# A change to a kernel

A Trainium2 kernel in Tile. Each change is traced through the code before it is run; then its result is given, and at the end why.

## The inputs

From the reference program:

~~~python
D_MODEL = 1024
BATCH = 1
SEQ = 512
DEPTH = 2
N_A_LAYERS = DEPTH // 2
N_B_LAYERS = DEPTH - N_A_LAYERS
PLE_DIM = 256
SSM_DIM = D_MODEL
SSM_GROUP_DIM = 16
SSM_GROUPS = SSM_DIM // SSM_GROUP_DIM
SSM_STATE = 64
SSM_CHUNK = 128
N_HEADS = 8
HEAD_DIM = 64
Q_BLOCK = 128
REL_BUCKETS = 32
REL_MAX_EXACT = REL_BUCKETS // 2
REL_MAX_DIST = 128
D_FF = 2816
CONV_WIDTH = 3
NEG_INF = -1e30
EPS = 1e-6
kernel_name = "yoco_s5_diffattn_convffn_hybrid"
~~~

The reference program's inputs, by name, type and shape:

~~~text
x: float32 [1, 512, 1024]
p: float32 [2, 1, 512, 256]
ssm_norm: float32 [1, 1024]
ssm_w_in: float32 [1, 1024, 1024]
ssm_log_dt: float32 [1, 64]
ssm_lambda_re: float32 [1, 64, 64]
ssm_lambda_im: float32 [1, 64, 64]
ssm_b_re: float32 [1, 64, 64, 16]
ssm_b_im: float32 [1, 64, 64, 16]
ssm_c_re: float32 [1, 64, 16, 64]
ssm_c_im: float32 [1, 64, 16, 64]
ssm_d: float32 [1, 1024]
ssm_w_glu: float32 [1, 1024, 2048]
kv_norm: float32 [1024]
kv_w: float32 [1024, 2048]
k_norm: float32 [64]
attn_norm: float32 [1, 1024]
attn_w_q: float32 [1, 1024, 1024]
q_norm: float32 [1, 64]
lambda_q1: float32 [1, 64]
lambda_k1: float32 [1, 64]
lambda_q2: float32 [1, 64]
lambda_k2: float32 [1, 64]
subln: float32 [1, 128]
attn_w_o: float32 [1, 1024, 1024]
rel_bias: float32 [32, 8]
ffn_norm: float32 [2, 1024]
ffn_w_up: float32 [2, 1024, 5632]
ffn_conv_w: float32 [2, 3, 5632]
ffn_conv_b: float32 [2, 5632]
ffn_w_down: float32 [2, 2816, 1024]
ple_norm: float32 [2, 1024]
ple_w_gate: float32 [2, 1024, 1024]
ple_w_proj: float32 [2, 256, 1024]
~~~

## The kernel

This version passes the check below.

~~~python
import math
from contextlib import ExitStack
import numpy as np
import concourse.bass as bass
import concourse.tile as tile
from concourse import mybir
from concourse.masks import make_identity
F32 = mybir.dt.float32
F32R = mybir.dt.float32r
BF16 = mybir.dt.bfloat16
AF = mybir.ActivationFunctionType
ALU = mybir.AluOpType
AX = mybir.AxisListType
PSUM = bass.MemoryType.PSUM
P = 128
D = 1024
T = 512
NT = T // P
KD = D // P
DFF = 2816
NF = DFF // P
PLE = 256
EPS = 1e-6
NH = 8
SSM_GROUPS = 64
HD = 64
REL = 32
NEG_INF = -1e30
BANKS = {"mm": 2, "sc": 2, "aux": 2, "tp": 2}
LAM_INIT = 0.8 - 0.6 * math.exp(-0.3)
def two_pi_parts():
    a = math.floor(2 * math.pi * 2 ** 9) / 2 ** 9
    b = math.floor((2 * math.pi - a) * 2 ** 21) / 2 ** 21
    return a, b, 2 * math.pi - a - b
MAGIC = 1.5 * 2.0 ** 23
TWO_PI = two_pi_parts()
LN2 = (math.floor(math.log(2.0) * 2 ** 14) / 2 ** 14, math.log(2.0) - math.floor(math.log(2.0) * 2 ** 14) / 2 ** 14)
PI_LOW = float(np.nextafter(np.float32(math.pi), np.float32(0)))
TURN = float(np.nextafter(np.float32(2 * math.pi), np.float32(0)))
class Trunk:
    def __init__(self, ctx, tc, io):
        self.tc, self.nc, self.io = tc, tc.nc, io
        nc = self.nc
        pool = lambda name, **k: ctx.enter_context(tc.tile_pool(name=name, **k))
        self.cpool = pool("const", bufs=1)
        self.wpool = pool("weights", bufs=6)
        self.npool = pool("norm", bufs=2)
        self.psum = pool("psum", bufs=1, space=PSUM)
        self.ident = self.cpool.tile([P, P], F32, name="ident")
        make_identity(nc, self.ident)
        self.flip = self.cpool.tile([P, P], F32, name="flip")
        self.mhalf = self.cpool.tile([P, 16], F32, name="mhalf")
        nc.vector.memset(self.mhalf, -0.5)
        self.xall = self.cpool.tile([P, NT, D], F32, name="x")
        self.x = [self.xall[:, t, :] for t in range(NT)]
        self.junk = self.cpool.tile([P, D], BF16, name="junk")
        self.hTh = self.cpool.tile([P, KD, T], F32R, name="hTh")
        self.hTl = self.cpool.tile([P, KD, T], F32R, name="hTl")
        self.cw = self.cpool.tile([P, 2 * NF, 4], F32, name="cw")
        self.neglam = self.cpool.tile([P, 1], F32, name="neglam")
        self.qgain = self.cpool.tile([P, 1], F32, name="qgain")
        self.gains = self.cpool.tile([P, 4, KD], F32, name="gains")
        self.nw = self.nb = 0
        self.later = []
    def bank(self, name, tag=None):
        if tag is None:
            tag = ("mm", "sc")[self.nb % 2]
            self.nb += 1
        return self.psum.tile([P, 512], F32, tag=tag, name=name, bufs=BANKS[tag])
    def stage(self, src):
        st = self.wpool.tile([P, 1024], F32, tag="wst", name=f"wst{self.nw}", bufs=5)
        self.nw += 1
        self.nc.sync.dma_start(st, src)
        return st
    def weight(self, src, g=None):
        return self.split(self.stage(src), g)
    def split(self, st, g=None):
        nc = self.nc
        hi = self.wpool.tile([P, 1024], F32R, tag="whi", name=f"hi_{st.name}")
        lo = self.wpool.tile([P, 1024], F32R, tag="wlo", name=f"lo_{st.name}")
        if g is None:
            nc.scalar.copy(hi, st)
            nc.vector.tensor_tensor(lo, st, hi.bitcast(F32), ALU.subtract)
            return hi, lo
        for k in range(2):
            c = slice(512 * k, 512 * k + 512)
            nc.scalar.activation(hi[:, c], st[:, c], AF.Copy, scale=g[:, k:k + 1])
            nc.vector.scalar_tensor_tensor(lo[:, c], st[:, c], g[:, k:k + 1], hi[:, c].bitcast(F32),
                                           ALU.mult, ALU.subtract)
        return hi, lo
    def weights(self, src, g=None):
        return [self.weight(src[k], None if g is None else g[:, 2 * k:2 * k + 2]) for k in range(KD // 2)]
    def mm3(self, out, lhs, rhs, start, stop):
        nc = self.nc
        (ah, al), (bh, bl) = lhs, rhs
        nc.tensor.matmul(out, ah, bh, start=start, stop=False)
        nc.tensor.matmul(out, ah, bl, start=False, stop=False)
        nc.tensor.matmul(out, al, bh, start=False, stop=stop)
    def norm(self, nm):
        nc = self.nc
        g = self.npool.tile([P, D], F32, tag="gain", name=f"g_{nm}")
        nc.sync.dma_start(g, self.io[nm].broadcast_to([P, D]))
        def step(t):
            rs = self.npool.tile([P, 1], F32, tag="rs", name=f"rs_{nm}{t}", bufs=4)
            nc.gpsimd.tensor_tensor(rs, self.mean_square(t, nm), self.mhalf[:, 0:1], ALU.pow)
            xn = self.npool.tile([P, D], F32, tag="xn", name=f"xn_{nm}{t}")
            nc.vector.scalar_tensor_tensor(xn, self.x[t], rs[:, 0:1], g, ALU.mult, ALU.mult)
            for c in range(2):
                self.turn(xn, t, c, nm)
        return step
    def mean_square(self, t, nm, on_dve=False):
        nc = self.nc
        ss = self.npool.tile([P, 1], F32, tag="ss", name=f"ss_{nm}{t}", bufs=4)
        if on_dve:
            nc.vector.tensor_tensor_reduce(self.junk, self.x[t], self.x[t], 1.0, 0.0, ALU.mult, ALU.add, ss)
        else:
            nc.scalar.activation(self.junk, self.x[t], AF.Square, accum_out=ss)
        ms = self.npool.tile([P, 1], F32, tag="ms", name=f"ms_{nm}{t}", bufs=4)
        nc.vector.tensor_scalar(ms, ss, 1.0 / D, EPS, ALU.mult, ALU.add)
        return ms
    def turn(self, x, t, c, nm, tag="tp"):
        ps = self.bank(f"tp_{nm}{t}_{c}", tag)
        for j in range(4):
            k = 4 * c + j
            self.nc.tensor.transpose(ps[:, j * P:(j + 1) * P], x[:, k * P:(k + 1) * P], self.ident)
        self.split_hT(ps, 4 * c, t)
    def split_hT(self, ps, k, t):
        oh = self.hTh[:, k:k + 4, t * P:(t + 1) * P]
        ol = self.hTl[:, k:k + 4, t * P:(t + 1) * P]
        src = ps.rearrange("p (k t) -> p k t", k=4)
        self.nc.scalar.copy(oh, src)
        self.nc.vector.tensor_tensor(ol, src, oh.bitcast(F32), ALU.subtract)
    def load_conv(self, i):
        self.nc.sync.dma_start(self.cw, self.io["conv"][i])
    def ffn(self, i, nxt, order=(0, 1), before=None, after=None):
        nc, tc, io = self.nc, self.tc, self.io
        with ExitStack() as ctx:
            fp = ctx.enter_context(tc.tile_pool(name=f"ffn{i}", bufs=2))
            inter = {}
            for a, b in ((0, 12), (12, NF)):
                fs = range(a, b)
                if a == 0:
                    fs = range(2, b)
                    w = [self.up_weights(i, f) for f in range(2)]
                    ps = [self.up_banks(i, f) for f in range(2)]
                    for hf in order:
                        for f in range(2):
                            self.up(ps[f], w[f], slice(hf * 256, hf * 256 + 256))
                    for f in range(2):
                        inter[f] = self.conv_gate(i, f, fp, ps[f])
                for f in fs:
                    if a == 0 and f == b - 4 and before:
                        before()
                    w = self.up_weights(i, f)
                    ps = self.up_banks(i, f)
                    self.up(ps, w, slice(0, T))
                    inter[f] = self.conv_gate(i, f, fp, ps)
                for nb in range(2):
                    last = b == NF and nb == 1
                    n = nxt() if last else None
                    w = [self.weight(io["w_down"][i, nb, k // 2]) for k in range(a, b, 2)]
                    wk = lambda k: [p.rearrange("p (k n) -> p k n", k=2)[:, k % 2, :] for p in w[(k - a) // 2]]
                    po = [self.bank(f"dn{i}_{a}_{nb}_{t}") for t in range(NT)]
                    mid = a + 6 if last else b
                    def down(k, t):
                        self.mm3(po[t], [z[:, t * P:(t + 1) * P] for z in inter[k]], wk(k), k == a, k == b - 1)
                    for k in range(a, mid):
                        for t in range(NT):
                            down(k, t)
                    for t in range(NT):
                        for k in range(mid, b):
                            down(k, t)
                        if last and t:
                            n(t - 1)
                        self.add_x(t, nb, po[t])
                    if last:
                        n(NT - 1)
                    if a == 0 and nb == 0 and after:
                        after()
            return n
    def up_weights(self, i, f):
        return [self.weight(self.io["w_up"][i, f, c]) for c in range(2)]
    def up_banks(self, i, f):
        return [self.bank(f"up{i}_{f}_{s}") for s in range(2)]
    def up(self, ps, w, c):
        for s in range(2):
            for k in range(KD):
                wk = [z.rearrange("p (k s n) -> p k s n", k=4, s=2)[:, k % 4, s, :] for z in w[k // 4]]
                self.mm3(ps[s][:, c], wk, (self.hTh[:, k, c], self.hTl[:, k, c]), k == 0, k == KD - 1)
    def conv_gate(self, i, f, fp, ps):
        nc = self.nc
        acc = []
        for s in range(2):
            n = f + s * NF
            c = fp.tile([P, T], F32, tag=f"acc{s}", name=f"acc{i}_{f}_{s}")
            nc.scalar.activation(c, ps[s], AF.Identity, bias=self.cw[:, n, 3:4], scale=self.cw[:, n, 2:3])
            nc.vector.scalar_tensor_tensor(c[:, 1:], ps[s][:, :T - 1], self.cw[:, n, 1:2], c[:, 1:], ALU.mult, ALU.add)
            nc.vector.scalar_tensor_tensor(c[:, 2:], ps[s][:, :T - 2], self.cw[:, n, 0:1], c[:, 2:], ALU.mult, ALU.add)
            acc.append(c)
        nc.scalar.activation(acc[0], acc[0], AF.Gelu_apprx_tanh)
        nc.vector.tensor_tensor(acc[1], acc[0], acc[1], ALU.mult)
        ih = fp.tile([P, T], F32R, tag="ih", name=f"ih{i}_{f}", bufs=14)
        il = fp.tile([P, T], F32R, tag="il", name=f"il{i}_{f}", bufs=14)
        nc.scalar.copy(ih, acc[1])
        nc.vector.tensor_tensor(il, acc[1], ih.bitcast(F32), ALU.subtract)
        return ih, il
    def ple(self, i, me, nxt):
        nc, tc, io = self.nc, self.tc, self.io
        with ExitStack() as ctx:
            pp = ctx.enter_context(tc.tile_pool(name=f"ple{i}", bufs=2))
            pT = self.weight(io["pT"][i])
            pk = lambda k, t: [z.rearrange("p (k t) -> p k t", k=2)[:, k, t * P:(t + 1) * P] for z in pT]
            for nb in range(2):
                n = nxt() if nb else None
                wp = self.weight(io["w_proj"][i, nb, 0])
                wpk = lambda k: [z.rearrange("p (k n) -> p k n", k=2)[:, k, :] for z in wp]
                w = self.weights(io["w_gate"][i, nb], self.gains[:, 2 + i])
                pg = [self.bank(f"pg{i}_{nb}_{t}") for t in range(NT)]
                if nb:
                    for t in range(NT):
                        self.project_k(pg[t], w, t, 0, KD // 2)
                for t in range(NT):
                    pr = self.bank(f"pr{i}_{nb}_{t}", "aux")
                    for k in range(2):
                        self.mm3(pr, pk(k, t), wpk(k), k == 0, k == 1)
                    self.project_k(pg[t], w, t, KD // 2 if nb else 0, KD)
                    if nb and t:
                        n(t - 1)
                    s = pp.tile([P, 512], F32, tag="sg", name=f"sg{i}_{nb}_{t}")
                    nc.scalar.activation(s, pg[t], AF.Sigmoid, scale=me.rs[:, t:t + 1])
                    nc.vector.tensor_tensor(s, pr, s, ALU.mult)
                    self.add_x(t, nb, s)
            n(NT - 1)
            return n
    def ssm_load(self, sp):
        nc, io = self.nc, self.io
        xk = io["x"].rearrange("t p d -> (t p) d").rearrange("(k j) d -> k j d", j=4)
        par = sp.tile([P, 292], F32, name="s5", bufs=1)
        st = []
        for j in range(4):
            nc.sync.dma_start(self.x[j], xk[:, j, :])
            if j == 0:
                nc.sync.dma_start(par, io["s5"])
            st.append(self.stage(io["w_in"][0, j]))
        self.gssm, self.maskS, self.dskip = par[:, :8], par[:, 8:10], par[:, 10:42]
        self.lr, self.li, self.grid, self.dsrc = par[:, 42:74], par[:, 74:106], par[:, 106:130], par[:SSM_GROUPS, 130:]
        self.arena = [self.wpool.tile([P, D], F32, tag="wst", name=f"arena{n}", bufs=5) for n in range(2)]
        return st
    def ssm_dt(self, sp):
        nc, V = self.nc, self.nc.vector
        dsrc = self.dsrc
        self.halfpi = sp.tile([P, 1], F32, name="halfpi", bufs=1)
        V.memset(self.halfpi, math.pi / 2)
        V.memset(dsrc[:, 161:162], math.e)
        nc.gpsimd.tensor_tensor(dsrc[:, 160:161], dsrc[:, 161:162], dsrc[:, 160:161], ALU.pow)
        V.tensor_scalar(dsrc[:, 128:160], dsrc[:, 128:160], dsrc[:, 160:161], None, ALU.mult)
        dps = self.bank("dt", "sc")
        nc.tensor.matmul(dps[:, :32], dsrc[:, :128], dsrc[:, 128:160], start=True, stop=True)
        self.dt = self.arena[1][:, 64:96]
        V.tensor_copy(self.dt, dps[:, :32])
    def ssm_params(self, sp):
        nc, io = self.nc, self.io
        n = [0, 0]
        arena, arena2 = self.arena
        def tl(shape=None):
            if shape is None:
                n[1] += 1
                if n[1] > 32:
                    return arena2[:, 888 + 32 * (n[1] - 33):888 + 32 * (n[1] - 32)]
                return arena[:, 32 * (n[1] - 1):32 * n[1]]
            n[0] += 1
            return sp.tile(list(shape), F32, name=f"sp{n[0]}", bufs=1)
        V, A_, S_, M_ = nc.vector, ALU.add, ALU.subtract, ALU.mult
        def tt(a, b, op, o=None):
            o = tl() if o is None else o
            V.tensor_tensor(o, a, b, op)
            return o
        def ts(a, s1, op0, s2=None, op1=None, o=None):
            o = tl() if o is None else o
            if op1 is None:
                V.tensor_scalar(o, a, s1, None, op0)
            else:
                V.tensor_scalar(o, a, s1, s2, op0, op1)
            return o
        lr, li, grid = self.lr, self.li, self.grid
        halfpi, dt = self.halfpi, self.dt
        mag = self.exp(tt(lr, dt, M_), tl, sp.tile([P, 32], mybir.dt.int32, name="sp_int", bufs=1))
        th = tt(li, dt, M_)
        t = tl()
        turns = ts(th, 1.0 / (2 * math.pi), M_, MAGIC, A_, t)
        V.tensor_scalar(turns, turns, MAGIC, None, S_)
        r = th
        for cst in TWO_PI:
            o = tl()
            V.scalar_tensor_tensor(o, turns, -cst, r, M_, A_)
            r = o
        r = ts(r, PI_LOW, ALU.min, -PI_LOW, ALU.max)
        sn, cs, ab = tl(), tl(), tl()
        nc.scalar.activation(ab, r, AF.Abs)
        nc.scalar.activation(sn, r, AF.Sin)
        nc.scalar.activation(cs, ab, AF.Sin, bias=halfpi[:, 0:1], scale=-1.0)
        oc = tl((P, 2, 32, 4))
        pw = lambda i: (oc[:, 0, :, i - 1], oc[:, 1, :, i - 1])
        cm = [tl() for _ in range(4)]
        def cmul(a, b, o):
            for t, x, y in zip(cm, (a[0], a[1], a[0], a[1]), (b[0], b[1], b[1], b[0])):
                tt(x, y, M_, t)
            tt(cm[0], cm[1], S_, o[0])
            tt(cm[2], cm[3], A_, o[1])
        tt(mag, cs, M_, pw(1)[0])
        tt(mag, sn, M_, pw(1)[1])
        cmul(pw(1), pw(1), pw(2))
        cmul(pw(2), pw(1), pw(3))
        cmul(pw(2), pw(2), pw(4))
        m2 = tt(mag, mag, M_)
        self.mag4 = tt(m2, m2, M_, tl((P, 32)))
        den = tt(tt(lr, lr, M_), tt(li, li, M_), A_)
        rden = tl()
        V.reciprocal(rden, den)
        wc = tl((P, 2, 32, 4))
        f = (wc[:, 0, :, 3], wc[:, 1, :, 3])
        am1 = ts(pw(1)[0], -1.0, A_)
        ai = pw(1)[1]
        tt(tt(tt(am1, lr, M_), tt(ai, li, M_), A_), rden, M_, f[0])
        tt(tt(tt(ai, lr, M_), tt(am1, li, M_), S_), rden, M_, f[1])
        for j in range(3):
            cmul(f, pw(3 - j), (wc[:, 0, :, j], wc[:, 1, :, j]))
        self.wc, self.oc = wc, oc
        ph = ts(r, 2.0 / math.pi, M_)
        q = ts(ph, MAGIC, A_, MAGIC, S_)
        ph = tt(ph, q, S_)
        hi = tl()
        V.tensor_copy(hi.bitcast(F32R), ph)
        lo = tt(ph, hi, S_)
        fr = tl((P, 32, 24))
        big = [P, 32, 24]
        g3 = grid.rearrange("p (o n) -> p o n", o=1).broadcast_to(big)
        bc = lambda z: z.rearrange("p (n o) -> p n o", o=1).broadcast_to(big)
        V.tensor_tensor(fr, g3, bc(hi), M_)
        rn = arena2[:, 120:888].rearrange("p (q n) -> p q n", q=32)
        V.tensor_scalar(rn, fr, MAGIC, MAGIC, A_, S_)
        V.tensor_tensor(fr, fr, rn, S_)
        V.tensor_tensor(rn, g3, bc(lo), M_)
        V.tensor_tensor(fr, fr, rn, A_)
        self.frac = fr
        self.toep = [sp.tile([P, 512], F32, name=f"toep{n}", bufs=1) for n in range(2)]
        for t in self.toep:
            nc.gpsimd.memset(t, 0.0)
        self.decay = [sp.tile([P, 512], F32, name=f"decay{n}", bufs=1) for n in range(2)]
        self.first = tl((P, P))
        nc.gpsimd.memset(self.first, 1.0)
        nc.gpsimd.memset(self.first[:, 0:1], 0.0)
        self.magic = tl((P, 1))
        nc.gpsimd.memset(self.magic, MAGIC)
    def exp(self, x, tl, itile):
        V, A_, S_, M_ = self.nc.vector, ALU.add, ALU.subtract, ALU.mult
        n, r, p = tl(), tl(), tl()
        V.tensor_scalar(x, x, 88.0, -87.0, ALU.min, ALU.max)
        V.tensor_scalar(n, x, 1.0 / math.log(2.0), MAGIC, M_, A_)
        V.tensor_scalar(n, n, MAGIC, None, S_)
        V.scalar_tensor_tensor(r, n, -LN2[0], x, M_, A_)
        V.scalar_tensor_tensor(r, n, -LN2[1], r, M_, A_)
        V.tensor_scalar(p, r, 1.0 / 5040, 1.0 / 720, M_, A_)
        V.tensor_tensor(p, p, r, M_)
        for c in (1.0 / 120, 1.0 / 24, 1.0 / 6, 0.5, 1.0):
            V.scalar_tensor_tensor(p, p, c, r, A_, M_)
        V.tensor_scalar(n, n, 127.0, 2.0 ** 23, A_, M_)
        V.tensor_copy(itile, n)
        V.scalar_tensor_tensor(p, p, 1.0, itile.bitcast(F32), A_, M_)
        return p
    def ssm_tables(self, sp, b):
        nc = self.nc
        fr = self.frac[:, 4 * b:4 * b + 4, :]
        sh = [P, 4, 8, 16]
        s = sp.tile([P, 512], F32, tag="ang", name=f"ang{b}", bufs=1)
        v = s.rearrange("p (q a b) -> p q a b", q=4, a=8)
        a = fr[:, :, :8].rearrange("p q (a o) -> p q a o", o=1).broadcast_to(sh)
        c = fr[:, :, 8:].rearrange("p q (o b) -> p q o b", o=1).broadcast_to(sh)
        nc.vector.tensor_tensor(v, a, c, ALU.add)
        r = sp.tile([P, 512], F32, tag="rnd", name=f"rnd{b}", bufs=1)
        nc.scalar.activation(r, s, AF.Identity, bias=self.magic[:, 0:1])
        nc.vector.scalar_tensor_tensor(s, r, MAGIC, s, ALU.subtract, ALU.subtract)
        sn = sp.tile([P, 512], F32, tag="sin", name=f"sin{b}", bufs=2)
        cs = sp.tile([P, 512], F32, tag="cos", name=f"cos{b}", bufs=2)
        dk = self.decay[b % 2]
        for q in range(4):
            c = slice(q * P, (q + 1) * P)
            nc.scalar.activation(dk[:, c], self.first, AF.Copy, scale=self.mag4[:, 4 * b + q:4 * b + q + 1])
        nc.scalar.activation(sn, s, AF.Sin, scale=-TURN)
        nc.scalar.activation(r, s, AF.Abs)
        nc.scalar.activation(cs, r, AF.Sin, bias=self.halfpi[:, 0:1], scale=-TURN)
        return cs, sn, dk
    def cprod(self, sp, coef, mat, b, nm, conj):
        V, n = self.nc.vector, 4
        sh = [P, 4, n, 16]
        o = sp.tile([P, 2, 4, n, 16], F32, tag=f"{nm}c", name=f"{nm}c{b}", bufs=1)
        k = [coef[:, r, 4 * b:4 * b + 4, :].rearrange("p q (n o) -> p q n o", o=1).broadcast_to(sh) for r in range(2)]
        m = [mat[:, r].rearrange("p q (o c) -> p q o c", o=1).broadcast_to(sh) for r in range(2)]
        t = sp.tile([P, 4, n, 16], F32, tag=f"{nm}t", name=f"{nm}t{b}", bufs=1)
        V.tensor_tensor(o[:, 0], k[0], m[0], ALU.mult)
        V.tensor_tensor(t, k[1], m[1], ALU.mult)
        V.tensor_tensor(o[:, 0], o[:, 0], t, ALU.subtract)
        t = sp.tile([P, 4, n, 16], F32, tag=f"{nm}t", name=f"{nm}t2_{b}", bufs=1)
        V.tensor_tensor(o[:, 1], k[0], m[1], ALU.mult)
        V.tensor_tensor(t, k[1], m[0], ALU.mult)
        if conj:
            V.scalar_tensor_tensor(o[:, 1], o[:, 1], -1.0, t, ALU.mult, ALU.subtract)
        else:
            V.tensor_tensor(o[:, 1], o[:, 1], t, ALU.add)
        return o
    def pad(self, dst, src):
        for g in range(2):
            self.nc.scalar.activation(dst[:, :, :, g, :], src, AF.Copy, scale=self.maskS[:, g:g + 1])
    def ssm_coefs(self, sp, b):
        bc = sp.tile([P, 2, 2, 4, 16], F32, tag="bc", name=f"bc{b}", bufs=2)
        self.nc.sync.dma_start(bc, self.io["s5_bc"][b])
        return bc, self.cprod(sp, self.wc, bc[:, 0], b, "w", True), self.cprod(sp, self.oc, bc[:, 1], b, "o", False)
    def ssm_prep(self, sp, b, coefs):
        nc = self.nc
        bc, wc, oc = coefs
        wp = sp.tile([P, 8, 4, 2, 16], F32, tag="wp", name=f"wp{b}", bufs=1)
        self.pad(wp, wc.rearrange("p r q n c -> p (r q) n c"))
        op = sp.tile([P, 8, 5, 2, 16], F32, tag="op", name=f"op{b}", bufs=2)
        self.pad(op[:, :, 1:], oc.rearrange("p r q n c -> p (r q) n c"))
        self.pad(op[:, :, 0:1], bc[:, 1].rearrange("p r q (o c) -> p (r q) o c", o=1))
        op = op.rearrange("p (r q) n g c -> p r q (n g c)", r=2)
        wp = wp.rearrange("p (r q) n g c -> p r q (n g c)", r=2)
        ctrl = sp.tile([P, 2, 512], F32, tag="ctrl", name=f"ctrl{b}", bufs=2)
        for r in range(2):
            ps = self.bank(f"ct{b}_{r}", "tp")
            for q in range(4):
                nc.tensor.transpose(ps[:, q * P:(q + 1) * P], wp[:, r, q, :], self.ident)
            nc.scalar.copy(ctrl[:, r, :], ps)
        return ctrl, wp, op
    def ssm_toep(self, sp, b, wp, op):
        nc = self.nc
        ps = self.bank(f"toep{b}", "tp")
        for q in range(4):
            for r in range(2):
                nc.tensor.matmul(ps[:32, q * P:(q + 1) * P], wp[:, r, q, 96:128], op[:, r, q, 0:128],
                                 start=(r == 0), stop=(r == 1))
        toep = self.toep[b % 2]
        tv = toep.rearrange("p (q n) -> p q n", q=4)
        pv = ps.rearrange("p (q n) -> p q n", q=4)
        dm = sp.tile([32, 4, 32], F32, tag="dm", name=f"dm{b}", bufs=1)
        nc.gpsimd.tensor_tensor(dm, self.ident[:32, :32].rearrange("p (o c) -> p o c", o=1).broadcast_to([32, 4, 32]),
                                self.dskip[:32, 4 * b:4 * b + 4].rearrange("p (q o) -> p q o", o=1).broadcast_to([32, 4, 32]),
                                ALU.mult)
        nc.scalar.copy(tv[:32, :, 32:], pv[:32, :, 32:])
        nc.vector.tensor_tensor(tv[:32, :, :32], pv[:32, :, :32], dm, ALU.add)
        for j in range(1, 4):
            nc.scalar.copy(tv[32 * j:32 * j + 32, :, 32 * j:], tv[:32, :, :P - 32 * j])
        return toep
    def ssm_turn_u(self, sp, b, U):
        nc = self.nc
        ps = self.bank(f"ut{b}", "tp")
        for q in range(4):
            nc.tensor.transpose(ps[:, q * P:(q + 1) * P], U[:, (4 * b + q) * P:(4 * b + q + 1) * P], self.ident)
        uc = sp.tile([P, 512], F32, tag="uc", name=f"uc{b}", bufs=2)
        nc.scalar.copy(uc, ps)
        return uc
    def ssm_inputs(self, b, uc, ctrl):
        v = [self.bank(f"v{b}_{r}", "aux") for r in range(2)]
        for r in range(2):
            for q in range(4):
                c = slice(q * P, (q + 1) * P)
                self.nc.tensor.matmul(v[r][:, c], ctrl[:, r, c], uc[:, c], start=True, stop=True)
        return v
    def ssm_states(self, sp, b, v, tab):
        nc, V = self.nc, self.nc.vector
        cs, sn, dk = tab
        za = self.npool.tile([P, 2, 512], F32, tag="xn", name=f"za{b}")
        zb = self.npool.tile([P, 2, 512], F32, tag="xn", name=f"zb{b}")
        k4 = lambda z: z.rearrange("p (q k) -> p q k", q=4)
        new = lambda z: k4(z)[:, :, 1:]
        old = lambda z: k4(z)[:, :, :P - 1]
        zero = lambda z: nc.gpsimd.memset(z.rearrange("p r (q k) -> p r q k", q=4)[:, :, :, 0:1], 0.0)
        zero(za)
        V.tensor_tensor(new(za[:, 0]), old(v[0]), old(cs), ALU.mult)
        V.tensor_tensor(new(zb[:, 1]), old(v[0]), old(sn), ALU.mult)
        V.tensor_tensor(new(zb[:, 0]), old(v[1]), old(sn), ALU.mult)
        V.tensor_tensor(new(za[:, 1]), old(v[1]), old(cs), ALU.mult)
        V.tensor_tensor(new(za[:, 0]), new(za[:, 0]), new(zb[:, 0]), ALU.subtract)
        V.tensor_tensor(new(za[:, 1]), new(za[:, 1]), new(zb[:, 1]), ALU.add)
        for r in range(2):
            V.tensor_tensor_scan(zb[:, r], dk, za[:, r], 0.0, ALU.mult, ALU.add)
        xs = self.npool.tile([P, 2, 512], F32, tag="gain", name=f"xs{b}")
        xz = sp.tile([P, 2, 512], F32, tag="xz", name=f"xz{b}", bufs=1)
        zero(xs)
        zero(xz)
        V.tensor_tensor(new(xs[:, 0]), new(zb[:, 0]), old(cs), ALU.mult)
        V.scalar_tensor_tensor(new(xs[:, 1]), new(zb[:, 0]), -1.0, old(sn), ALU.mult, ALU.mult)
        V.tensor_tensor(new(xz[:, 0]), new(zb[:, 1]), old(sn), ALU.mult)
        V.tensor_tensor(new(xz[:, 1]), new(zb[:, 1]), old(cs), ALU.mult)
        return xs, xz
    def ssm_out(self, sp, b, op, toep, uc, xs):
        nc = self.nc
        y = self.bank(f"y{b}", "tp")
        for q in range(4):
            c = slice(q * P, (q + 1) * P)
            nc.tensor.matmul(y[:, c], uc[:, c], toep[:, c], start=True, stop=False)
            for z in xs:
                for r in range(2):
                    nc.tensor.matmul(y[:, c], z[:, r, c], op[:, r, q, 32:], start=False, stop=(r == 1 and z is xs[1]))
        g = sp.tile([P, 4, 4, 32], F32, tag="g", name=f"g{b}", bufs=2)
        nc.scalar.activation(g.rearrange("p i q e -> p q i e"), y.rearrange("p (q i e) -> p q i e", q=4, i=4),
                             AF.Gelu_apprx_tanh)
        return g
    def ssm_turn(self, b, g):
        nc, V = self.nc, self.nc.vector
        ps = self.bank(f"gt{b}", "tp")
        for i in range(4):
            nc.tensor.transpose(ps[:, i * P:(i + 1) * P], g[:, i].rearrange("p q e -> p (q e)"), self.ident)
        oh = self.hTh[:, b, :].rearrange("p (k i) -> p i k", i=4)
        ol = self.hTl[:, b, :].rearrange("p (k i) -> p i k", i=4)
        src = ps.rearrange("p (i k) -> p i k", i=4)
        nc.scalar.copy(oh, src)
        V.tensor_tensor(ol, src, oh.bitcast(F32), ALU.subtract)
    def ssm(self, nxt):
        nc, tc, io = self.nc, self.tc, self.io
        with ExitStack() as ctx:
            sp = ctx.enter_context(tc.tile_pool(name="ssm", bufs=1))
            st = self.ssm_load(sp)
            n = Raw(self, "ssm")
            u0 = Accumulate(self, io["w_in"][0], "u0")
            for c in range(2):
                for j in range(4):
                    self.turn(self.x[j], j, c, "ssm", ("tp", "aux")[j % 2])
                if c == 0:
                    self.ssm_dt(sp)
                for k in range(4):
                    if k % 2 == 0:
                        i = 2 * c + k // 2
                        u0.w.append(self.split(st[i], self.gssm[:, 2 * i:2 * i + 2]))
                    u0.step(4 * c + k)
            for j in range(4):
                n.scale(j, True)
            U = self.xall.rearrange("p a b -> p (a b)")
            Uv = U.rearrange("p (q j e) -> p q j e", j=4, e=32)
            def done(nb):
                def f(j, ps):
                    nc.scalar.activation(Uv[:, nb * 16:(nb + 1) * 16, j, :], ps.rearrange("p (q e) -> p q e", e=32),
                                         AF.Copy, scale=n.rs[:, j:j + 1])
                return f
            for j in range(4):
                done(0)(j, u0.ps[j])
            self.ssm_params(sp)
            gv = Accumulate(self, io["w_glu"][0], "gv0")
            tab, coefs, prep, toep, uc, ins, xs, gs = ({} for _ in range(8))
            on = lambda n: 0 <= n < 8
            for b in range(-2, 11):
                if on(b + 2):
                    coefs[b + 2] = self.ssm_coefs(sp, b + 2)
                if on(b):
                    xs[b] = self.ssm_states(sp, b, ins[b], tab[b])
                if on(b + 1):
                    uc[b + 1] = self.ssm_turn_u(sp, b + 1, U)
                    prep[b + 1] = self.ssm_prep(sp, b + 1, coefs[b + 1])
                    toep[b + 1] = self.ssm_toep(sp, b + 1, *prep[b + 1][1:])
                if on(b - 3):
                    gv.step(b - 3)
                if on(b - 1):
                    self.ssm_turn(b - 1, gs[b - 1])
                if on(b + 1):
                    ins[b + 1] = self.ssm_inputs(b + 1, uc[b + 1], prep[b + 1][0])
                if on(b):
                    gs[b] = self.ssm_out(sp, b, prep[b][2], toep[b], uc[b], xs[b])
                if b == 0:
                    self.project(io["w_in"][1], "u1", True, done(1), self.gssm)
                if on(b + 2):
                    tab[b + 2] = self.ssm_tables(sp, b + 2)
            self.load_x()
            self.load_conv(0)
            for nb in range(2):
                val = {}
                def keep(t, ps):
                    if t % 2 == 0:
                        val[t // 2] = sp.tile([P, 2, 512], F32, tag="ctrl", name=f"val{nb}_{t}", bufs=2)
                    nc.scalar.copy(val[t // 2][:, t % 2], ps)
                def gate(t, ps):
                    s = sp.tile([P, 512], F32, tag="g", name=f"gate{nb}_{t}", bufs=2)
                    nc.scalar.activation(s, ps, AF.Sigmoid)
                    nc.vector.tensor_tensor(s, s, val[t // 2][:, t % 2], ALU.mult)
                    self.add_x(t, nb, s)
                if nb == 0:
                    for t in range(NT):
                        keep(t, gv.ps[t])
                else:
                    self.project(io["w_glu"][nb], f"gv{nb}", False, keep)
                self.project(io["w_glu"][nb + 2], f"gg{nb}", True, gate, nxt=nxt if nb else None, split=KD // 2 - 2 * nb)
    def load_tables(self):
        nc, io = self.nc, self.io
        a = self.tab = self.wpool.tile([P, D], F32, tag="wst", name="tables_in", bufs=5)
        nc.vector.memset(a[:REL + 1, 640:640 + NH], NEG_INF)
        nc.sync.dma_start(a[:REL, 640:640 + NH], io["rel_bias"])
        nc.sync.dma_start(a[:REL + 1, :640], io["onehot"])
        nc.sync.dma_start(a[:, 704:704 + 4 * HD], io["lam"].broadcast_to([P, 4 * HD]))
        nc.sync.dma_start(a[:, 960:962], io["qk_norm"])
        nc.sync.dma_start(self.gains, io["gains"])
        nc.sync.dma_start(self.flip, io["flip"])
    def tables(self):
        nc, io, V = self.nc, self.io, self.nc.vector
        a = self.tab
        b = self.wpool.tile([P, D], F32, tag="wst", name="tables_out", bufs=5)
        lv, qk = a[:, 704:704 + 4 * HD], a[:, 960:962]
        for c0, c1 in ((0, 512), (512, 640)):
            ps = self.bank(f"rel{c0}", "tp")
            nc.tensor.matmul(ps[:NH, :c1 - c0], a[:REL + 1, 640:640 + NH], a[:REL + 1, c0:c1], start=True, stop=True)
            V.tensor_copy(b[:NH, c0:c1], ps[:NH, :c1 - c0])
        self.rel = nc.dram_tensor("rel_scratch", (NH, 640), F32).ap()
        nc.sync.dma_start(self.rel, b[:NH, :640])
        lv = lv.rearrange("p (a b d) -> p a b d", a=2, b=2)
        pr = b[:, 640:640 + 2 * HD].rearrange("p (a d) -> p a d", a=2)
        sm, ee, ex = (b[:, 768 + 2 * n:770 + 2 * n] for n in range(3))
        V.tensor_tensor(pr, lv[:, :, 0, :], lv[:, :, 1, :], ALU.mult)
        V.tensor_reduce(sm, pr, AX.X, ALU.add)
        V.memset(ee, math.e)
        nc.gpsimd.tensor_tensor(ex, ee, sm, ALU.pow)
        V.scalar_tensor_tensor(self.neglam, ex[:, 1:2], -LAM_INIT, ex[:, 0:1], ALU.add, ALU.subtract)
        V.scalar_tensor_tensor(self.qgain, qk[:, 0:1], HD ** -0.5, qk[:, 1:2], ALU.mult, ALU.mult)
    def strip(self, dst):
        src = bass.AP(self.rel.tensor, self.rel.offset, [[1, P], [640, NH], [1, T]])
        self.nc.scalar.dma_start(dst, src)
    def rhs(self, w, k):
        return [z.rearrange("p (k n) -> p k n", k=2)[:, k % 2, :] for z in w[k // 2]]
    def hT(self, k, t):
        c = slice(t * P, (t + 1) * P)
        return self.hTh[:, k, c], self.hTl[:, k, c]
    def project(self, src, nm, by_tokens, done, gain=None, nxt=None, split=KD // 2):
        n = nxt() if nxt else None
        w = self.weights(src, gain)
        if by_tokens:
            ps = [self.bank(f"{nm}_{t}") for t in range(NT)]
            for t in range(NT):
                self.project_k(ps[t], w, t, 0, split)
            for t in range(NT):
                self.project_k(ps[t], w, t, split, KD)
                if n and t:
                    n(t - 1)
                done(t, ps[t])
            if n:
                n(NT - 1)
            return
        acc = Accumulate(self, src, nm, w)
        for k in range(KD):
            acc.step(k)
        for t in range(NT):
            done(t, acc.ps[t])
    def flush(self):
        todo, self.later = self.later, []
        for f in todo:
            f()
    def project_t(self, w, nm, t, tag=None):
        ps = self.bank(f"{nm}_{t}", tag)
        self.project_k(ps, w, t, 0, KD)
        return ps
    def project_k(self, ps, w, t, k0, k1):
        for k in range(k0, k1):
            self.mm3(ps, self.hT(k, t), self.rhs(w, k), k == 0, k == KD - 1)
    def head_norm(self, ps, nb, t, dst, ap, nm, scale, ident, me):
        nc = self.nc
        v3 = lambda z: z.rearrange("p (a d) -> p a d", d=HD)
        kn = ap.tile([P, 512], F32, tag="tmp", name=f"{nm}n{nb}_{t}", bufs=3)
        nc.scalar.activation(kn, ps, AF.Square)
        ss = ap.tile([P, 8], F32, tag="ss", name=f"{nm}s{nb}_{t}", bufs=4)
        nc.vector.tensor_reduce(ss, v3(kn), AX.X, ALU.add)
        nc.vector.tensor_scalar(ss, ss, 1.0 / HD, me.em[:, t:t + 1], ALU.mult, ALU.add)
        rs = ap.tile([P, 8, 1], F32, tag="rs", name=f"{nm}r{nb}_{t}", bufs=4)
        nc.gpsimd.tensor_tensor(rs[:, :, 0], ss, self.mhalf[:, :8], ALU.pow)
        nc.vector.tensor_tensor(v3(kn), v3(ps), rs.broadcast_to([P, 8, HD]), ALU.mult)
        def rest():
            tp = self.bank(f"{nm}t{nb}_{t}", "tp")
            for j in range(4):
                nc.tensor.transpose(tp[:, j * P:(j + 1) * P], kn[:, j * P:(j + 1) * P], ident)
            out = dst[:, 4 * nb:4 * nb + 4, t * P:(t + 1) * P]
            src = tp.rearrange("p (h t) -> p h t", h=4)
            if scale is None:
                nc.scalar.copy(out, src)
            else:
                nc.scalar.activation(out, src, AF.Copy, scale=scale)
        self.later.append(rest)
    def attention(self, me, nxt):
        nc, tc, io = self.nc, self.tc, self.io
        with ExitStack() as ctx:
            ap = ctx.enter_context(tc.tile_pool(name="attn", bufs=1))
            strip = ap.tile([P, NH, T], F32, name="strip")
            kT = ap.tile([P, NH, T], F32, name="kT")
            qT = ap.tile([P, NH, T], F32, name="qT")
            v = ap.tile([P, NT, NH * 2 * HD], F32, name="v")
            sg = ap.tile([P, P], F32, name="sublng")
            c = (qT, kT, v, strip, sg, ap)
            def block(nm, src, g, done):
                w = self.weights(src, g)
                tag = None if nm[-1] == "0" else "mm"
                def unit(t):
                    ps = self.project_t(w, nm, t, tag)
                    self.flush()
                    done(t, ps)
                return [lambda t=t: unit(t) for t in range(NT)]
            def keys(n):
                return block(f"k{n}", io["kv_w"][n], self.gains[:, 0], lambda t, ps: self.head_norm(ps, n, t, kT, ap, "k", None, self.ident, me))
            def values(n):
                def done(t, ps):
                    nc.scalar.activation(v[:, t, n * 512:(n + 1) * 512], ps, AF.Copy, scale=me.rs[:, t:t + 1])
                return block(f"v{n}", io["kv_w"][2 + n], self.gains[:, 0], done)
            def queries(n):
                return block(f"q{n}", io["w_q"][n], self.gains[:, 1],
                             lambda t, ps: self.head_norm(ps, n, t, qT, ap, "q", self.qgain[:, 0:1], self.flip, me))
            for b in (keys, queries, values):
                for f in b(0):
                    f()
                if b is keys:
                    self.strip(strip)
                    nc.scalar.dma_start(sg, io["subln"].broadcast_to([P, P]))
            todo = []
            for b in (keys, queries, values):
                todo += [lambda b=b, t=t: self.later_block(b, t)() for t in range(NT)]
            self.flush()
            nc.vector.tensor_scalar(sg, sg, 1.0 - LAM_INIT, None, ALU.mult)
            self.heads(0, c, todo, lambda qb: None)
            self.flush()
            wo = self.weights(io["w_o"][0])
            self.load_conv(1)
            def out(qb):
                todo.append(lambda: (self.turn_out(1, qb, v), self.add_x(qb, 0, self.project_t(wo, "wo0", qb, "mm"))))
            todo = [lambda qb=qb: self.turn_out(0, qb, v) for qb in range(NT)]
            self.heads(1, c, todo, out)
            self.project(io["w_o"][1], "wo1", True, lambda t, ps: self.add_x(t, 1, ps), nxt=nxt)
    def later_block(self, b, t):
        if t == 0:
            self.blk = b(1)
        return self.blk[t]
    def heads(self, hb, c, todo, done):
        work = [(qb, i) for qb in reversed(range(NT)) for i in range(4)]
        rate = len(todo) / sum(qb + 1 for qb, i in work)
        due, prev = 0.0, None
        for cur in work + [None]:
            if cur:
                qb, i = cur
                if i == 0:
                    po = self.bank(f"o{qb}_{hb}", "aux")
                    r0 = c[-1].tile([P, 4], F32, tag="r0", name=f"r0_{qb}_{hb}", bufs=2)
                st = (qb, i, po, r0, self.scores(qb, 4 * hb + i, r0[:, i:i + 1], c))
                due += rate * (qb + 1)
            while todo and (due >= 0.999 or not cur):
                todo.pop(0)()
                due -= 1
            if prev:
                qb, i, po_, r0_, s = prev
                self.values(qb, 4 * hb + i, po_[:, i * P:(i + 1) * P], s, c)
                if i == 3:
                    self.sub_norm(qb, hb, po_, r0_, c)
                    done(qb)
            prev = st if cur else None
        while todo:
            todo.pop(0)()
    def scores(self, qb, h, r0, c):
        nc = self.nc
        qT, kT, v, strip, sg, ap = c
        w = (qb + 1) * P
        nm = f"{qb}_{h}"
        s = self.npool.tile([P, 2, T], F32, tag=("xn", "gain")[h % 2], name=f"s{nm}")
        mx = ap.tile([P, 2], F32, tag="mx", name=f"mx{nm}", bufs=4)
        sm = ap.tile([P, 2], F32, tag="sm", name=f"sm{nm}", bufs=4)
        for c in range(2):
            ps = self.bank(f"s{nm}_{c}", "sc")
            r = slice(c * HD, (c + 1) * HD)
            nc.tensor.matmul(ps[:, :w], qT[r, h, qb * P:(qb + 1) * P], kT[r, h, :w], start=True, stop=True)
            nc.vector.tensor_tensor_reduce(s[:, c, :w], ps[:, :w], strip[:, h, T - w:], -1.0, 3e38,
                                           ALU.add, ALU.min, mx[:, c:c + 1])
            nc.scalar.activation(s[:, c, :w], s[:, c, :w], AF.Exp, bias=mx[:, c:c + 1], scale=-1.0,
                                 accum_out=sm[:, c:c + 1])
        r1 = ap.tile([P, 2], F32, tag="r1", name=f"r1{nm}", bufs=4)
        nc.vector.reciprocal(r1[:, 0:1], sm[:, 1:2])
        nc.vector.tensor_scalar(r1[:, 1:2], sm[:, 0:1], r1[:, 0:1], self.neglam[:, 0:1], ALU.mult, ALU.mult)
        nc.vector.reciprocal(r0, sm[:, 0:1])
        nc.vector.scalar_tensor_tensor(s[:, 0, :w], s[:, 1, :w], r1[:, 1:2], s[:, 0, :w], ALU.mult, ALU.add)
        return s[:, 0]
    def values(self, qb, h, po, s, c):
        nc = self.nc
        v, ap = c[2], c[-1]
        w = (qb + 1) * P
        pt = self.bank(f"pt{qb}_{h}", "tp")
        for k in range(qb + 1):
            nc.tensor.transpose(pt[:, k * P:(k + 1) * P], s[:, k * P:(k + 1) * P], self.ident)
        aT = ap.tile([P, 512], F32, tag="tmp", name=f"aT{qb}_{h}", bufs=3)
        nc.scalar.copy(aT[:, :w], pt[:, :w])
        for k in range(qb + 1):
            nc.tensor.matmul(po, aT[:, k * P:(k + 1) * P], v[:, k, h * P:(h + 1) * P], start=(k == 0), stop=(k == qb))
    def sub_norm(self, qb, hb, po, r0, c):
        nc = self.nc
        v, sg, ap = c[2], c[4], c[5]
        sq = ap.tile([P, 4], F32, tag="osq", name=f"osq{qb}_{hb}", bufs=2)
        for i in range(4):
            nc.scalar.activation(self.junk[:, i * P:(i + 1) * P], po[:, i * P:(i + 1) * P], AF.Square,
                                 scale=r0[:, i:i + 1], accum_out=sq[:, i:i + 1])
        nc.vector.tensor_scalar(sq, sq, 1.0 / P, EPS, ALU.mult, ALU.add)
        rs = ap.tile([P, 4], F32, tag="ors", name=f"ors{qb}_{hb}", bufs=2)
        nc.gpsimd.tensor_tensor(rs, sq, self.mhalf[:, :4], ALU.pow)
        nc.vector.tensor_tensor(rs, rs, r0, ALU.mult)
        for i in range(4):
            nc.vector.scalar_tensor_tensor(v[:, qb, (4 * hb + i) * P:(4 * hb + i + 1) * P], po[:, i * P:(i + 1) * P],
                                           rs[:, i:i + 1], sg, ALU.mult, ALU.mult)
    def turn_out(self, hb, qb, v):
        tp = self.bank(f"ot{qb}_{hb}", "tp")
        for i in range(4):
            self.nc.tensor.transpose(tp[:, i * P:(i + 1) * P], v[:, qb, (4 * hb + i) * P:(4 * hb + i + 1) * P], self.flip)
        self.split_hT(tp, 4 * hb, qb)
    def add_x(self, t, nb, ps):
        xs = self.x[t][:, nb * 512:(nb + 1) * 512]
        self.nc.vector.tensor_tensor(xs, ps, xs, ALU.add)
    def load_x(self, ts=range(NT)):
        for t in ts:
            self.nc.sync.dma_start(self.x[t], self.io["x"][t])
    def store_t(self, t):
        self.nc.sync.dma_start(self.io["out"][t], self.x[t])
class Raw:
    def __init__(self, k, nm):
        self.k, self.nm = k, nm
        self.rs, self.em = (k.npool.tile([P, NT], F32, tag=n, name=f"{n}_{nm}") for n in ("rsx", "em"))
    def __call__(self, t):
        for c in range(2):
            self.k.turn(self.k.x[t], t, c, self.nm)
        self.scale(t)
    def scale(self, t, on_dve=False):
        k = self.k
        ms = k.mean_square(t, self.nm, on_dve)
        k.nc.gpsimd.tensor_tensor(self.rs[:, t:t + 1], ms, k.mhalf[:, 0:1], ALU.pow)
        k.nc.vector.tensor_scalar(self.em[:, t:t + 1], ms, EPS, None, ALU.mult)
class Accumulate:
    def __init__(self, k, src, nm, w=None):
        self.k, self.src, self.nm, self.w = k, src, nm, w or []
        self.ps = None
    def step(self, k):
        if self.ps is None:
            self.ps = [self.k.bank(f"{self.nm}_{t}") for t in range(NT)]
        if k // 2 >= len(self.w):
            self.w.append(self.k.weight(self.src[k // 2]))
        for t in range(NT):
            self.k.mm3(self.ps[t], self.k.hT(k, t), self.k.rhs(self.w, k), k == 0, k == KD - 1)
def onehot():
    n = np.arange(T)
    f = np.float32
    big = np.maximum(n, REL // 2).astype(f)
    large = REL // 2 + (np.log(big / f(REL // 2)) / f(math.log(8.0)) * f(REL // 2)).astype(np.int32)
    bucket = np.where(n < REL // 2, n, np.minimum(large, REL - 1))
    o = np.zeros((REL + 1, 640), f)
    for m in range(640):
        o[bucket[511 - m] if m <= 511 else REL, m] = 1.0
    return o
def pack(inp):
    a = {k: np.asarray(v) for k, v in inp.items()}
    c = np.ascontiguousarray
    def rhs(w):
        k, n = w.shape[-2:]
        w = w.reshape(w.shape[:-2] + (k // 256, 2, 128, n // 512, 512))
        r = w.ndim - 5
        return c(w.transpose(*range(r), r + 3, r + 0, r + 2, r + 1, r + 4)).reshape(w.shape[:r] + (n // 512, k // 256, 128, 1024))
    L = a["ffn_w_up"].shape[0]
    o = {"x": c(a["x"].reshape(NT, P, D))}
    up = a["ffn_w_up"].reshape(L, 2, 4, P, 2, NF, P)
    o["w_up"] = c(up.transpose(0, 5, 1, 3, 2, 4, 6)).reshape(L, NF, 2, P, 1024)
    o["w_down"] = rhs(a["ffn_w_down"])
    o["w_gate"] = rhs(a["ple_w_gate"])
    o["w_proj"] = rhs(a["ple_w_proj"])
    cw = np.concatenate([a["ffn_conv_w"], a["ffn_conv_b"][:, None]], 1).reshape(L, 4, 2 * NF, P)
    o["conv"] = c(cw.transpose(0, 3, 2, 1))
    o["pT"] = c(a["p"].reshape(L, T, 2, P).transpose(0, 3, 2, 1)).reshape(L, P, 1024)
    for i in range(L):
        o[f"ffn_g{i}"] = a["ffn_norm"][i:i + 1]
    st = lambda n: a[n][0].reshape(32, 2, 64).transpose(1, 2, 0).reshape(P, 32)
    gi = np.arange(SSM_GROUPS)[:, None]
    sel = np.concatenate([gi % 2 == np.arange(P)[None] // 64, gi // 2 == np.arange(32)[None]], 1).astype(np.float32)
    grid = np.tile(np.concatenate([16 * np.arange(8), np.arange(16)]).astype(np.float32), (P, 1))
    mask = (np.arange(P)[:, None] // 64 == np.arange(2)[None]).astype(np.float32)
    dsk = np.tile(a["ssm_d"][0].reshape(32, 32).T, (4, 1))
    cols = lambda g: g.reshape(KD, P).T
    dt = np.zeros((P, 162), np.float32)
    dt[:SSM_GROUPS, :160] = sel
    dt[:SSM_GROUPS, 160] = a["ssm_log_dt"][0]
    o["s5"] = np.concatenate([cols(a["ssm_norm"]), mask, dsk, st("ssm_lambda_re"), st("ssm_lambda_im"), grid, dt], 1)
    bm = lambda n: a[n][0].reshape(32, 2, 64, 16).transpose(1, 2, 0, 3).reshape(P, 8, 4, 16)
    cm = lambda n: a[n][0].reshape(32, 2, 16, 64).transpose(1, 3, 0, 2).reshape(P, 8, 4, 16)
    bc = np.stack([bm("ssm_b_re"), bm("ssm_b_im"), cm("ssm_c_re"), cm("ssm_c_im")], 0)
    o["s5_bc"] = c(bc.transpose(2, 1, 0, 3, 4)).reshape(8, P, 2, 2, 4, 16)
    o["w_in"] = rhs(a["ssm_w_in"][0])
    o["w_glu"] = rhs(a["ssm_w_glu"][0])
    o["kv_w"] = rhs(a["kv_w"])
    o["w_q"] = rhs(a["attn_w_q"][0])
    o["w_o"] = rhs(a["attn_w_o"][0])
    o["gains"] = c(np.stack([cols(g) for g in (a["kv_norm"], a["attn_norm"], *a["ple_norm"])], 1))
    o["subln"] = a["subln"]
    o["lam"] = np.concatenate([a[n] for n in ("lambda_q1", "lambda_k1", "lambda_q2", "lambda_k2")], 1)
    o["qk_norm"] = c(np.stack([np.tile(a["q_norm"][0], 2), np.tile(a["k_norm"], 2)], 1))
    o["rel_bias"] = a["rel_bias"]
    o["onehot"] = onehot()
    o["flip"] = np.eye(P, dtype=np.float32)[::-1]
    return o
def trunk(tc, io):
    with ExitStack() as ctx:
        k = Trunk(ctx, tc, io)
        k.ssm(lambda: k.norm("ffn_g0"))
        n = k.ffn(0, lambda: Raw(k, "ple0"), before=k.load_tables, after=k.tables)
        n = k.ple(0, n, lambda: Raw(k, "kvq"))
        k.attention(n, lambda: k.norm("ffn_g1"))
        n = k.ffn(1, lambda: Raw(k, "ple1"))
        k.ple(1, n, lambda: k.store_t)
def kernel(**inputs):
    import concourse.bacc as bacc
    from concourse.bass_utils import run_bass_kernel_spmd
    nc = bacc.Bacc("TRN2", target_bir_lowering=False, num_devices=1)
    arrays, io = {}, {}
    for name, a in pack(inputs).items():
        a = np.ascontiguousarray(a)
        arrays[f"in_{name}"] = a
        io[name] = nc.dram_tensor(f"in_{name}", a.shape, mybir.dt.from_np(a.dtype), kind="ExternalInput").ap()
    io["out"] = nc.dram_tensor("out_0", (NT, P, D), F32, kind="ExternalOutput").ap()
    with tile.TileContext(nc) as tc:
        trunk(tc, io)
    r = run_bass_kernel_spmd(nc, [arrays], core_ids=[0])
    return r.results[0]["out_0"].reshape(1, T, D)
~~~

## The check

Each version is built for the chip and then run in the instruction-level simulator with its race detector on. The run must end, and the outputs must be finite and agree with the reference within bounds. A version can fail by a data race, a semaphore race, a deadlock, NaN or inf, wrong values, a read of memory that it has not written, or a refusal by the build. The simulator fills memory that was never written with NaN and refuses most reads of bytes that still belong to an earlier tile. Tile gives a tile its slot at its first write; tiles of one tag take their slots in the order in which the code first writes them, while other ready work may be reordered; a deadlock over slots is found when the kernel is built.

## Change 1, to the kernel above

~~~diff
--- before.py
+++ after.py
@@ -712,46 +712,65 @@
                 if b is keys:
                     self.strip(strip)
                     nc.scalar.dma_start(sg, io["subln"].broadcast_to([P, P]))
-            todo = []
-            for b in (keys, queries, values):
-                todo += [lambda b=b, t=t: self.later_block(b, t)() for t in range(NT)]
+            units = lambda b: [lambda t=t: self.later_block(b, t)() for t in range(NT)]
             self.flush()
             nc.vector.tensor_scalar(sg, sg, 1.0 - LAM_INIT, None, ALU.mult)
-            self.heads(0, c, todo, lambda qb: None)
+            self.heads(0, c, [], units(keys) + units(queries), lambda qb: None)
             self.flush()
-            wo = self.weights(io["w_o"][0])
-            self.load_conv(1)
+            wo = []
+            def turn():
+                wo.extend(self.weights(io["w_o"][0]))
+                self.load_conv(1)
+                for qb in reversed(range(NT)):
+                    self.turn_out(0, qb, v)
             def out(qb):
-                todo.append(lambda: (self.turn_out(1, qb, v), self.add_x(qb, 0, self.project_t(wo, "wo0", qb, "mm"))))
-            todo = [lambda qb=qb: self.turn_out(0, qb, v) for qb in range(NT)]
-            self.heads(1, c, todo, out)
-            self.project(io["w_o"][1], "wo1", True, lambda t, ps: self.add_x(t, 1, ps), nxt=nxt)
+                if qb:
+                    todo.append(lambda: self.turn_out(1, qb, v))
+                    todo.append(lambda: self.add_x(qb, 0, self.project_t(wo, "wo0", qb, "mm")))
+            todo = []
+            self.heads(1, c, units(values) + [turn], todo, out)
+            n = nxt()
+            w = self.weights(io["w_o"][1])
+            ps = [self.bank(f"wo1_{t}") for t in range(NT)]
+            for t in range(NT):
+                self.project_k(ps[t], w, t, 0, 4)
+            self.turn_out(1, 0, v)
+            self.add_x(0, 0, self.project_t(wo, "wo0", 0, "aux"))
+            for t in range(NT):
+                self.project_k(ps[t], w, t, 4, KD)
+                if t:
+                    n(t - 1)
+                self.add_x(t, 1, ps[t])
+            n(NT - 1)
+            return n
     def later_block(self, b, t):
         if t == 0:
             self.blk = b(1)
         return self.blk[t]
-    def heads(self, hb, c, todo, done):
+    def heads(self, hb, c, first, todo, done, lag=2):
         work = [(qb, i) for qb in reversed(range(NT)) for i in range(4)]
         rate = len(todo) / sum(qb + 1 for qb, i in work)
-        due, prev = 0.0, None
-        for cur in work + [None]:
-            if cur:
-                qb, i = cur
+        due, st = 0.0, []
+        for n in range(len(work) + lag):
+            if n < len(work):
+                qb, i = work[n]
                 if i == 0:
                     po = self.bank(f"o{qb}_{hb}", "aux")
                     r0 = c[-1].tile([P, 4], F32, tag="r0", name=f"r0_{qb}_{hb}", bufs=2)
-                st = (qb, i, po, r0, self.scores(qb, 4 * hb + i, r0[:, i:i + 1], c))
-                due += rate * (qb + 1)
-            while todo and (due >= 0.999 or not cur):
+                st.append((qb, i, po, r0, self.scores(qb, 4 * hb + i, r0[:, i:i + 1], c)))
+                due += rate * (qb + 1) if rate else 1.0
+            if n < lag:
+                for f in first[n * len(first) // lag:(n + 1) * len(first) // lag]:
+                    f()
+            while todo and (due >= 0.999 or n >= len(work)):
                 todo.pop(0)()
                 due -= 1
-            if prev:
-                qb, i, po_, r0_, s = prev
+            if n >= lag:
+                qb, i, po_, r0_, s = st[n - lag]
                 self.values(qb, 4 * hb + i, po_[:, i * P:(i + 1) * P], s, c)
                 if i == 3:
                     self.sub_norm(qb, hb, po_, r0_, c)
                     done(qb)
-            prev = st if cur else None
         while todo:
             todo.pop(0)()
     def scores(self, qb, h, r0, c):
~~~

### Trace

1. The diff, hunk by hunk.
   - `todo` becomes `units(b)`. `heads(0)` gets keys(1) and queries(1) only.
   - values(1) and a new `turn` become `first` of `heads(1)`. `turn` loads `wo` (tags wst, whi, wlo), loads `cw`, and turns v columns 0:512 into hT k 0..3 (tag tp).
   - `out(qb)` skips qb 0 and queues two entries otherwise.
   - The final `project` is written out: four mm/sc banks, `w` (whi, wlo), k 0..3, then `turn_out(1, 0)`, then wo0 for qb 0 in an aux bank, then k 4..7 with `n`.
   - `heads` gains `first` and `lag=2`, keeping states in a list `st`.

2. Are score tiles overwritten under lag 2? Trip n calls `scores(n)` and then `values(n-2)`. The tag is `("xn", "gain")[h % 2]`, so xn holds heads n and n-2, and gain holds n-1 (n-3 was read on the previous trip). Each has two slots. Trip 2: xn holds works 0 and 2, and `values` reads 0. Trip 3: gain holds 1 and 3. Trips 16 and 17 write none and read 14 and 15. Two slots suffice exactly.

3. The other tags in `heads`. `po` and `r0` have two slots each. For qb 3 they are used until trip 5. For qb 2 they are named at trip 4, with `r0` written there by the reciprocal. For qb 1 they come at trip 8, and qb 2's last use is at trip 9, so two are live. The tags mx, sm and r1 are consumed within `scores`. Tag tmp has three slots: one deferred `kn` plus an `aT` consumed inside its own `values`. `flush()` precedes the next `kn`. These counts hold.

4. List arithmetic. `heads(0)`: `first` is empty, so the slices are empty; the rate is 8/40 = 0.2. Trips 0..3 add 0.8 each, popping at trip 1 (due 1.6) and onward. At trip 16 `n >= len(work)` drains the rest. `heads(1)`: `todo` is empty, so the rate is 0/40 = 0.0 and `due` rises by 1.0. `first` has 5 entries: trip 0 runs 0:2 (values t 0, 1) and trip 1 runs 2:5 (t 2, t 3, `turn`). `done(3)` runs at trip 5 with due 6, and trip 6 pops both its entries, `turn_out(1,3)` first and the projection second. `done(1)` runs at trip 13 and `done(0)` at trip 17 adds nothing. `todo` is the same list object in `out` and in `heads`. No entry is lost.

5. Does any head read v, kT or qT before it is written? Heads 4..7 need kT and qT indices 4..7. Those come from keys(1) and queries(1), whose last `rest` is run by `self.flush()` after `heads(0)`. Heads 4..7 need v columns 512:1024, which all four value units write by trip 1. The first `values` call is on trip 2. Its k runs 0..3 and all four blocks exist by then. This closes.

6. Is v destroyed too soon? `sub_norm(qb)` overwrites v[:, qb] for its half. Work runs qb 3, 2, 1, 0, and qb' reads only k ≤ qb'. `sub_norm(3)` comes after works 0..3 of `values`, and works from 4 on read k ≤ 2. The lag does not reorder `values` calls.

7. hT reuse. `turn` overwrites hT k 0..3 at trip 1, after the four value units have issued their matmul reads in code order, and keys and queries finished in `heads(0)`. `turn_out(1, qb)` overwrites k 4..7 of the qb columns later still. The tracked write-after-read dependencies cover these. `turn` reads v columns 0:512 as left by `sub_norm(·, 0)`, while `sub_norm(·, 1)` touches only 512 upward. `cw` is free, since `ffn(0)` was its last reader.

8. Is the weight pool deadlocked at the end? whi and wlo have 6 slots. `wo` holds 4 until wo0 for qb 0, which comes in the code after `w = self.weights(io["w_o"][1])`. `w[0]` and `w[1]` take the two slots freed by values(1); `w[2]` and `w[3]` must wait for `wo` to end. `project_k(..., 0, 4)` uses `w[k // 2]` = 0, 0, 1, 1 only. `turn_out(1, 0)` needs a tp bank and v, and wo0 needs `wo`, hT and aux. None needs `w[2]`. So wo0 can finish, free the slots and let `w[2]` be split.

9. This needs the ACT and DVE splits of `w[2]` to be passed by `split_hT`, whose copies come later in the code. Other ready work may be reordered while a first write waits for its slot. The ssm loop already has a first write that waits for a reader later in the code: tag "wc" has one slot, and `ssm_coefs(b + 2)` is written in the code before `ssm_prep(b + 1)` reads the previous one. The slot dependence is of the same kind, though there VectorE writes and ScalarE reads, and has no cycle.

10. Remaining slots. Stages: w 0..3 take four of five wst slots, and the two that wait stay there harmlessly. In `turn`, wo 2 and 3 wait for value units earlier in the code. Norm's `g` takes a gain slot once the last odd head but one is read in `values`.

11. PSUM at the end. `ps` takes two mm and two sc banks by the parity of `nb`. The todo projections in mm and all scores precede them. wo0 uses aux, which has two banks and whose `po` tiles end with `sub_norm`. Each open group owns a bank: the first matmul starts at k == 0, and the second `project_k` call starts at 4 without start. The Trainium skill's PSUM page says a first-matmul flag clears the written bits over the whole bank on the quadrants that the matmul writes, so the transposes and wo0 in other banks leave the partial sums alone.

12. Residual order. `add_x(0, 0)` precedes every `n`, and wo0 for qb 3..1 was drained in `heads`. `n(t-1)` follows `add_x(t-1, 1)`, and `n(3)` follows the loop. `n(t-1)` writes hT columns of t-1, already read by both products. wo1 for t reads its own columns. The order is complete.

13. Operands. No new instruction form appears: GpSimd gets no PSUM, DMA gets no PSUM, and matmul widths stay at 512. No tile grows. `return n` is simply ignored by `trunk`.

14. Weighing. No fault has been found. The riskiest access is the split of `w[2]` into a slot of `wo` whose last read comes later in the code. It closes because `project_k(ps[t], w, t, 0, 4)` stops at `w[1]` and everything up to wo0 is free to run. The forecast is a pass, with a slot deadlock as the residual risk.

Verdict before the run: it passes the check (chance of passing: 87 in 100).

### Result

The version passed the check.

## Why change 1 passed

A near version read memory that it had not written, or went out of bounds:

~~~text
RuntimeError: Attempt to read data for sbuf tensor qT_5322 (id: 662) accessed memory that's potentially conflicting with
  - il0_12_3775 (line 203, 
~~~

From that version to this one:

~~~diff
--- before.py
+++ after.py
@@ -717,7 +717,7 @@
             nc.vector.tensor_scalar(sg, sg, 1.0 - LAM_INIT, None, ALU.mult)
             self.heads(0, c, [], units(keys) + units(queries), lambda qb: None)
+            self.flush()
             wo = []
             def turn():
-                self.flush()
                 wo.extend(self.weights(io["w_o"][0]))
                 self.load_conv(1)
@@ -761,5 +761,5 @@
                 due += rate * (qb + 1) if rate else 1.0
             if n < lag:
-                for f in first[n::lag]:
+                for f in first[n * len(first) // lag:(n + 1) * len(first) // lag]:
                     f()
             while todo and (due >= 0.999 or n >= len(work)):
~~~

`heads(1)` calls `scores` at trip 0 before it runs any `first` entry. Those scores read `qT[r, h, qb * P:(qb + 1) * P]` for h = 4, qb = 3.

The block is written by the `rest` closure of the t = 3 unit of queries(1). `head_norm` only queues it with `self.later.append(rest)`, and no later unit in `heads(0)` flushes it. The `self.flush()` directly after `heads(0)` runs that closure before the first score.

The near version has the flush inside `turn`. The next flush reached there is the one in the first values unit, which is still after the trip 0 scores. The message fits: a read of `qT_5322` meets bytes that belong to `il0_12_3775`, a tile of the first ffn. The printed part names no reading instruction, but in the code the trip 0 score of head 4 at qb 3 is the only read of `qT` that comes before its writer. The rule is the check's, that most reads of bytes that still belong to an earlier tile are refused, and the writer follows from the code.

The other differing line guards another place. `first[n::lag]` gives entries 0, 2 and 4 at trip 0, so `turn` would overwrite hT k 0..3 before value units 1 and 3 read it. The contiguous slices give 0:2 and then 2:5, which leaves `turn` last. That fault alone was not run; the message does not show it.

On a chip. No chip run of this version is shown, and a pass in the simulator leaves that open.

The trace in hindsight. The forecast was right. Step 5 decided it, naming the last `rest` and the flush after `heads(0)`. Step 4's slices 0:2 and 2:5, with step 7, close the hT order.

Step 4 is false in "At trip 16 `n >= len(work)` drains the rest": 0.2 × 40 = 8.0 is accrued by trip 15, so all 8 entries are popped by then and none remains.

Steps 8 and 9 rested partly on how far Tile may reorder around a waiting first write. The successful build settles that no slot deadlock arises. Step 14 ranked this split as riskiest, while the near version broke at the flush that step 5 had closed.

To carry over. When deferred closures and interleaved work lists are regrouped, find the flush that runs the last queued writer and check that it stands before the first read. Also list which entries each trip runs, so that an entry that overwrites a shared buffer follows all its readers.
